# A change to a kernel

A Trainium2 kernel in raw Bass. Each change is traced through the code before it is run; then its result is given, and at the end why.

## The inputs

From the reference program:

~~~python
D_MODEL = 1024
BATCH = 1
SEQ = 512
DEPTH = 1
DEC_BATCH = 1
DEC_SEQ = 32
PAST_LEN = 128
CHUNK = 64
N_HEADS = D_MODEL // 128
HEAD_DIM = 64
V_DIM = 2 * HEAD_DIM
QK_WIDTH = N_HEADS * 2 * HEAD_DIM
V_WIDTH = N_HEADS * V_DIM
ROT_DIM = HEAD_DIM // 4
ROPE_THETA = 500000.0
ATTN_SCALE = HEAD_DIM ** -0.5
Q_BLOCK = 128
POOL_WINDOWS = (2, 4, 8, 16)
N_POOL_GROUPS = 4
POOL_WIDTH = D_MODEL // 2
POOL_GROUP_DIM = POOL_WIDTH // N_POOL_GROUPS
POOL_BUF = max(POOL_WINDOWS) - 1
N_EXPERT_GROUPS = 4
EXPERTS_PER_GROUP = 4
N_EXPERTS = N_EXPERT_GROUPS * EXPERTS_PER_GROUP
EXPERT_TOP_K = 2
EXPERT_HIDDEN = D_MODEL // 2
IN_WIDTH = POOL_WIDTH + 2 * QK_WIDTH + V_WIDTH + 2 * D_MODEL
IN_SPLITS = (POOL_WIDTH, POOL_WIDTH + QK_WIDTH, POOL_WIDTH + 2 * QK_WIDTH, POOL_WIDTH + 2 * QK_WIDTH + V_WIDTH)
RMS_EPS = 1e-6
kernel_name = 'hybrid_pool_diffattn_hiermoe_stream_step'
~~~

The reference program's inputs, by name, type and shape:

~~~text
x_prompt: float32 [1, 512, 1024]
x_sample: float32 [1, 32, 1024]
cache_k: float32 [1, 1, 128, 8, 128]
cache_v: float32 [1, 1, 128, 8, 128]
state_pool: float32 [1, 1, 15, 512]
norm_mix_g: float32 [1, 1024]
w_in: float32 [1, 1024, 5632]
b_gate: float32 [1, 2048]
lambda_q1: float32 [1, 64]
lambda_k1: float32 [1, 64]
lambda_q2: float32 [1, 64]
lambda_k2: float32 [1, 64]
subln_g: float32 [1, 128]
pool_w: float32 [1, 4, 128, 128]
pool_scale: float32 [1, 512]
w_pool_branch: float32 [1, 512, 1024]
w_attn_branch: float32 [1, 1024, 1024]
w_out: float32 [1, 1024, 1024]
norm_ffn_g: float32 [1, 1024]
w_router_group: float32 [1, 1024, 4]
b_router_group: float32 [1, 4]
w_router_expert: float32 [1, 4, 1024, 4]
b_router_expert: float32 [1, 4, 4]
w_expert_gate: float32 [1, 16, 1024, 512]
w_expert_up: float32 [1, 16, 1024, 512]
w_expert_down: float32 [1, 16, 512, 1024]
final_norm_g: float32 [1024]
~~~

## The kernel

This version passes the check below. Parts that the changes do not touch are left out, as marked.

~~~python
import math
from contextlib import ExitStack
import concourse.bass as bass
import numpy as np
from concourse import mybir
F32 = mybir.dt.float32
F32R = mybir.dt.float32r
I32 = mybir.dt.int32
ALU = mybir.AluOpType
ACT = mybir.ActivationFunctionType
AX = mybir.AxisListType
P = 128
D = 1024
KD = D // P
SEQ, DEC, PAST = 512, 32, 128
TOK = SEQ + DEC
HALF = TOK // 2
NT = 5
LAST = P - DEC
HEADS, HD, CHUNK = 8, 64, 64
ORDER = (0, 1, 2, 4, 3)
POOLW, NG, GD, BUF = 512, 4, 128, 15
WINDOWS = (2, 4, 8, 16)
EPS = 1e-6
SCALE = HD ** -0.5
LAM_INIT = 0.8 - 0.6 * math.exp(-0.3 * 0)
ROT, THETA = 16, 500000.0
EXPERTS, EG, EPG, HID = 16, 4, 4, 512
Q0, GATE0 = POOLW, POOLW + 3 * D
NEG = -1e30
CLAMP, SQ_SCALE, MAP_SCALE = 2.0 ** 100, 2.0 ** -40, 2.0 ** -9
TILES_PER_EXPERT = -(-TOK // P)
ROWS = TILES_PER_EXPERT * EXPERTS
TILE_COLS = TILES_PER_EXPERT + 1
TAIL = 2
NO_ROW = 1024
UP_BANKS = (1, 7)
UW = BUF + SEQ + BUF + DEC
US = BUF + SEQ + BUF
SLOT = 1024
RA, S, RM = 4, 4, 24
C_ID, C_COS, C_SIN, C_INV, C_TRI, C_ONE = 0, 128, 288, 448, 508, 636
C_IOTA, C_VAL, C_LIST, C_STEP, C_TILE, C_NONE, C_SLOT, C_W = (
# ... lines 44 to 71 left out
def build(nc, a, o):
    base0 = nc.sbuf_base
    base0 = (base0 + 63) // 64 * 64
    K = 1024
    ends = [0]
    def at(name, off, shape, dt=F32):
        n = int(np.prod(shape[1:])) * 4
        ends[0] = max(ends[0], off + n)
        return nc.alloc_sbuf_tensor_at(name, shape, dt, offset=base0 + off)
    def region(off):
        pos = [off]
        def take(name, shape, dt=F32):
            t = at(name, pos[0], shape, dt)
            pos[0] += (int(np.prod(shape[1:])) * 4 + 31) // 32 * 32
            return t
        take.pos = pos
        return take
    with ExitStack() as ctx:
        sem = lambda n: ctx.enter_context(nc.semaphore(n))
# ... lines 91 to 104 left out
        rsx = small("rsx", [P, NT])
# ... lines 106 to 123 left out
        kept = small("kept", [P, NT], I32)
# ... lines 125 to 127 left out
        HR = 58 * K + 64
# ... lines 129 to 131 left out
        E = [hr("E0", [P, 2, 384]), hr("E1", [P, 2, 512])]
# ... lines 133 to 184 left out
        U = at("U", 153 * K, [P, NG, UW])
# ... lines 186 to 203 left out
        item_hot = at("item_hot", 195 * K, [P, 2, NT, TILE_COLS, EXPERTS], F32R)
        fy = at("fy", 99 * K, [P, NT, D])
        ob = at("ob", 139 * K, [P, NT, D])
        fsq = at("fsq", 159 * K, [P, 2, D])
        sq15 = at("sq15", 167 * K, [P, D])
        gb = at("gb", 203 * K, [P, D])
        rot = at("rot", 203 * K, [P, 4, 160])
        fin = at("fin", 203 * K + 160, [P, NT, HEADS])
# ... lines 212 to 216 left out
        ps = ctx.enter_context(nc.psum_tensor("ps", [P, 8, 512], F32))
        h2d = nc.dram_tensor("h2_rows", [TOK, D], F32, kind="Internal").ap()
        acc_rows = nc.dram_tensor("sum_rows", [TOK, D], F32, kind="Internal").ap()
        id_in, cst_in, w_small, x_in = sem("id_in"), sem("cst_in"), sem("w_small"), [sem(f"x_in{t}") for t in range(NT)]
        raw_in = [sem(f"raw_in{i}") for i in range(RA)]
        raw_h = [sem(f"raw_head{i}") for i in range(RA)]
        hi_done, lo_done, mm_done = sem("hi_done"), sem("lo_done"), sem("mm_done")
        dch, ach = sem("dve_chain"), sem("act_chain")
        ms_done, rt_done, xn_done, xt_mm, xt_hi, xt_lo = (sem(n) for n in (
            "ms_done", "root_done", "xn_done", "xt_mm", "xt_hi", "xt_lo"))
        st_in, st_mm, st_ev, pad_done = sem("state_in"), sem("state_mm"), sem("state_ev"), sem("pad_done")
        last_mm, ws_act, ws_dve, pool_done, dh_done, dl_done = (sem(n) for n in (
            "last_mm", "ws_act", "ws_dve", "pool_done", "pool_hi", "pool_lo"))
        out_done, lam_s, lam_e, lam_done = sem("out_done"), sem("lam_sums"), sem("lam_exp"), sem("lam_done")
        acc_mm, acc_ev, rope_done, vhi_done, vlo_done, ckv_in, kv_out = (sem(n) for n in (
            "acc_mm", "acc_ev", "rope_done", "vhi_done", "vlo_done", "ckv_in", "kv_out"))
        tr_mm, tr_hi, tr_lo, sc_mm, nb_done, exp_done, am_done, ta_mm, ath_done, atl_done, av_mm, av_ev = (
            sem(n) for n in ("tr_mm", "tr_hi", "tr_lo", "sc_mm", "nb_done", "exp_done", "am_done", "ta_mm",
                             "ath_done", "atl_done", "av_mm", "av_ev"))
        sq_done, cl_done, an_done, at_mm, at_hi, at_lo = sem("sq_done"), sem("clamp_done"), sem("an_done"), sem("at_mm"), sem("at_hi"), sem("at_lo")
        ab_sum, ab_hi, ab_lo, o_mm, o_ev = (sem(n) for n in (
            "ab_sum", "ab_hi", "ab_lo", "o_mm", "o_ev"))
        gb_in, h2_done, h2_mm, h2_ev, lg_mm, gd_done, ge_done, sel_done, pos_mm, hot_done, ls_mm, id_done, xg_clear = (
            sem(n) for n in ("gain_in", "h2_done", "h2_mm", "h2_ev", "lg_mm", "gd_done", "ge_done",
                             "sel_done", "pos_mm", "hot_done", "list_mm", "id_done", "xg_clear"))
        eps_done, warm_chain, dec_done = sem("eps_done"), sem("warm_chain"), sem("dec_done")
        cum_done, gb_mm, gb_ev, gate_done = sem("cum_done"), sem("gate_mm"), sem("gate_ev"), sem("gate_done")
        sp_go, pl_mm, pa_half = sem("sp_go"), sem("pool_map"), sem("pool_branch_half")
        m_raw = [sem(f"m_raw{i}") for i in range(RM)]
        m_hi, m_lo, m_mm, p_go, xg_mm, xg_hi, xg_lo = (sem(n) for n in (
            "m_hi", "m_lo", "m_mm", "pool_go", "xg_mm", "xg_hi", "xg_lo"))
        si_done, hid_done, hid_mm, hid_hi, hid_lo, y_ev = (sem(n) for n in (
            "silu_done", "hid_done", "hid_mm", "hid_hi", "hid_lo", "y_ev"))
        g_in = [sem(f"gather_in{i}") for i in range(2)]
        y_out = [sem(f"y_out{i}") for i in range(2)]
        Y0 = (3 * 16, 2 * 16)
        EXTRA = (ROWS - EXPERTS) // 2
        LAST_SQUARES = 4 * NT + 1
        eps_added = sem("eps_added")
        fy_in = [sem(f"fy_in{i}") for i in range(NT)]
        f_out, f_rt, f_done = (sem(n) for n in ("f_out", "f_root", "f_done"))
        ids_done, f_late = sem("ids_done"), sem("f_late")
        acc_in, wgt_done, lw_mm, lw_done = sem("acc_in"), sem("wgt_done"), sem("lw_mm"), sem("lw_done")
        y15_sum, rs15, y15_done = sem("last_sum"), sem("last_scale"), sem("last_done")
        g_ch, s_ch = sem("gather_copy"), sem("scatter_copy")
        id_m = cst[:, C_ID:C_ID + P]
        col = lambda t: slice(P * t, P * t + P) if t < 4 else slice(TOK - P, TOK)
        w_in = a["w_in"][0]
        def columns(w, c0, rows0, rows=4):
            return w[rows0 * P:(rows0 + rows) * P, c0:c0 + 256].rearrange("(k p) n -> p k n", p=P)
        ws, jobs = [], []
        def job(stage, i, views):
            jobs.append((stage, i, list(range(len(ws), len(ws) + len(views)))))
            ws.extend(views)
        for i in range(2):
            job("u", i, [columns(w_in, 256 * i, 4 * q) for q in range(2)])
        for i in range(4):
            job("gA", i, [columns(w_in, GATE0 + 256 * i, 4 * q) for q in range(2)])
            if i == 2:
                job("pl", 1, [a["pool_w"][0].rearrange("g c e -> c g e")])
                jobs.insert(len(jobs) - 2, ("pl", 0, [len(ws) - 1]))
            if i == 3:
                jobs.append(("last", 0, []))
        for i in range(4):
            job("pA", i, [columns(a["w_pool_branch"][0], 256 * i, 0)])
        H0 = len(ws)
        GB0 = H0 + 4 * HEADS
        AB0 = GB0 + 8
        O0 = AB0 + 8
        NCH = O0 + 8
        LAST_ROWS, MAP = (next(j for j, (s, i, _) in enumerate(jobs) if (s, i) == v) for v in (("last", 0), ("pl", 1)))
        act_jobs = [j for j, (s, _, _) in enumerate(jobs) if s != "pA"]
        dve_jobs = [j for j, (s, _, _) in enumerate(jobs) if s in ("pl", "pA")]
        count = lambda js, j: sum(1 for v in js if v <= j)
        WH = 768
        FINAL = (0, 4, 1, 2, 3)
        AT_BANKS = (0, 2, 4, 6, 4)
        LAST_TILE = ORDER[-1]
        HALVES = (slice(0, HD), slice(HD, P))
        X_BANKS, FIRST_SPLITS = (4, 0, 6, 2, 4), (-1, 0, 1, 2, 3)
        U_CUT = 2 * P
        U_HALVES = (slice(0, U_CUT), slice(U_CUT, TOK))
        GATE_BLOCKS = {1: (2,), 3: (3,), 5: (4,)}
        IDLE = (3, 2, 20, 12, 24, 0)
        def words(n):
            if n < H0:
                return 512 if n == jobs[MAP][2][0] else SLOT
            return WH if n < GB0 else SLOT
        def later_source(n):
            if n < AB0:
                m, q = divmod(n - GB0, 2)
                return columns(w_in, GATE0 + D + 256 * m, 4 * q)
            if n < O0:
                m, q = divmod(n - AB0, 2)
                return columns(a["w_attn_branch"][0], 256 * m, 4 * q)
            m, q = divmod(n - O0, 4)
            return a["w_out"][0][2 * P * q:2 * P * (q + 1), 512 * m:512 * (m + 1)].rearrange("(k p) n -> p k n", p=P)
        def head_source(h, k):
            return w_in[P * k:P * (k + 1), Q0:Q0 + 3 * D].rearrange(
                "p (s h c) -> p s h c", s=3, h=HEADS)[:, :, h, :]
        def arrival(n):
            return raw_in[n % RA], 16 * sum(1 for m in range(n + 1) if m % RA == n % RA and not H0 <= m < GB0)
        def raw_view(n, src):
            d = rawA[:, n % RA, 0:words(n)]
            return d.rearrange("p (k n) -> p k n", k=src.shape[1])
# ... lines 322 to 324 left out
        def split_slot(n):
            if n < O0:
                return wh[:, n % S, :], wl[:, n % S, :]
            m, q = divmod(n - O0, 4)
            if q < 2:
                sl = (O0 + 2 * m + q) % S
                return wh[:, sl, :], wl[:, sl, :]
            return woh[m][:, q - 2, :], wol[m][:, q - 2, :]
        block = ctx.enter_context(nc.Block())
        @block.sync
        def _(sp):
            xp, xs = a["x_prompt"][0], a["x_sample"][0]
            sp.dma_start(x[:, 0, :], xp[0:P]).then_inc(x_in[0], 16)
            def load(n, src):
                if n >= RA:
                    sp.wait_ge(lo_done, n - RA + 1)
                sp.dma_start(raw_view(n, src), src).then_inc(raw_in[n % RA], 16)
            for t in range(1, 4):
                sp.dma_start(x[:, t, :], xp[t * P:(t + 1) * P]).then_inc(x_in[t], 16)
            sp.dma_start(x[0:LAST, 4, :], xp[SEQ - LAST:SEQ]).then_inc(x_in[4], 16)
            sp.dma_start(x[LAST:P, 4, :], xs).then_inc(x_in[4], 16)
            for n in range(4):
# ... lines 347 to 367 left out
            def load_head(n, h, q):
                sp.wait_ge(lo_done, n - RA + 1)
                sp.sem_inc(sp_go, 1)
                for k in range(2):
                    d = rawA[:, (H0 + q) % RA, 384 * k:384 * k + 384].rearrange("p (s c) -> p s c", s=3)
                    sp.dma_start(d, head_source(h, 2 * q + k)).then_inc(raw_h[(H0 + q) % RA], 16)
# ... lines 374 to 394 left out
            def head_out(g):
                sp.wait_ge(rope_done, g + 1)
                sp.sem_inc(sp_go, 1)
                for j, (dp, ds) in enumerate(((new_k, new_ks), (new_v, new_vs))):
                    c = slice(P * (j + 1), P * (j + 2))
                    sp.dma_start(dp[:, g, :].rearrange("(t p) c -> p t c", p=P), qkv[:, 0:4, c]).then_inc(kv_out, 16)
                    sp.dma_start(ds[:, g, :], qkv[LAST:P, 4, c]).then_inc(kv_out, 16)
# ... lines 402 to 411 left out
            sp.wait_ge(an_done, 1)
            sp.dma_start(gb[:], a["norm_ffn_g"][0].partition_broadcast(P)).then_inc(gb_in, 16)
            def moe_load(slot, e, c):
                d = rawM[:, slot, :]
                if c < 4:
                    sp.dma_start(d.rearrange("p (k n) -> p k n", k=2), moe_src[0][e, 2 * P * c:2 * P * (c + 1), :].rearrange(
                        "(k p) n -> p k n", p=P)).then_inc(m_raw[slot], 16)
                elif c < 8:
                    half, q = divmod(c - 4, 2)
                    sp.dma_start(d.rearrange("p (k n) -> p k n", k=4),
                                 moe_src[1][e, 4 * P * q:4 * P * (q + 1), 256 * half:256 * (half + 1)].rearrange(
                                     "(k p) n -> p k n", p=P)).then_inc(m_raw[slot], 16)
                else:
                    sp.dma_start(d, moe_src[2][e, P * (c - 8):P * (c - 7), :]).then_inc(m_raw[slot], 16)
# ... lines 426 to 434 left out
            def start_sums(i):
                t = ORDER[i]
                sp.wait_ge(o_ev, NT + i + 1)
                dst, r = (acc_rows[t * P:(t + 1) * P], slice(0, P)) if t < 4 else (acc_rows[SEQ:TOK], slice(LAST, P))
                sp.dma_start(dst, x[r, t, :]).then_inc(acc_in, 16)
# ... lines 440 to 446 left out
            sp.wait_ge(h2_done, NT)
            sp.dma_start(gb[:], a["final_norm_g"].partition_broadcast(P)).then_inc(gb_in, 16)
            for par in range(2):
                sp.wait_ge(y_out[par], Y0[par])
# ... lines 451 to 453 left out
            def next_load(slot, e, c, n):
                sp.wait_ge(m_lo, n - RM + 1)
                sp.sem_inc(sp_go, 1)
                moe_load(slot, e, c)
# ... lines 458 to 469 left out
            pairs = sp.snap(more * EXTRA + EXPERTS // 2)
            sp.wait_ge(m_lo, 24 * pairs - 12)
            sp.wait_ge(y_out[0], 16 * pairs + Y0[0])
            for t in range(4):
                sp.dma_start(fy[:, t], acc_rows[P * t:P * (t + 1)]).then_inc(fy_in[t], 16)
                if t == 0:
                    sp.dma_start(fy[LAST:P, 4], acc_rows[SEQ:TOK]).then_inc(fy_in[4], 16)
                    sp.wait_ge(g_in[0], 16 * pairs + 16)
            for j, t in enumerate(FINAL[:3]):
                dst, r = (o["y_prompt"][0, t * P:(t + 1) * P], slice(0, P)) if t < 4 else (o["y_sample"][0], slice(LAST, P))
                sp.wait_ge(f_done, j + 1)
                sp.dma_start(dst, ob[r, t, :]).then_inc(f_out, 16)
            sp.wait_ge(f_out, 16 * 3)
            sp.wait_ge(f_late, 16 * 2)
            sp.wait_ge(kv_out, 64 * HEADS)
            sp.wait_ge(y_out[1], 16 * pairs + Y0[1] + 16)
        @block.gpsimd
        def _(pool):
            def gather(i, par, c=None):
                c = i if c is None else c
                pool.tensor_copy(idn[:, par:par + 1], idi[:, bass.ds(c, 1)]).then_inc(g_ch, 1)
                pool.wait_ge(g_ch, i - 1)
                pool.sem_inc(p_go, 1)
                fetch(par, idn[:, par:par + 1])
            def fetch(par, rows):
                pool.indirect_dma_start(xg[:, par, :], None, h2d[:, :], bass.IndirectOffsetOnAxis(ap=rows, axis=0),
                                        bounds_check=TOK - 1, oob_is_err=False).then_inc(g_in[par], 16)
            def scatter(i, ip, par, c=None):
                c = i if c is None else c
                pool.tensor_copy(ydn[:, par:par + 1], idi[:, bass.ds(c, 1)]).then_inc(s_ch, 1)
                pool.wait_ge(s_ch, i + 1)
                pool.sem_inc(p_go, 1)
                pool.wait_ge(y_ev, 2 * i + 3)
                pool.sem_inc(p_go, 1)
                pool.wait_ge(y_out[1 - par], 16 * ip + Y0[1 - par] + 16 * par)
                pool.sem_inc(p_go, 1)
                pool.indirect_dma_start(acc_rows[:, :], bass.IndirectOffsetOnAxis(ap=ydn[:, par:par + 1], axis=0),
                                        yb[:, par, :], None, bounds_check=TOK - 1, oob_is_err=False,
                                        compute_op=ALU.add).then_inc(y_out[par], 16)
            for i, t in enumerate(ORDER):
                pool.wait_ge(h2_done, i + 1)
                if t < 4:
                    pool.dma_start(h2d[t * P:(t + 1) * P], hb[:, i % 2, :]).then_inc(y_out[i % 2], 16)
                else:
                    pool.dma_start(h2d[SEQ:TOK], hb[LAST:P, i % 2, :]).then_inc(y_out[i % 2], 16)
            pool.wait_ge(o_mm, 2 * NT)
            pool.wait_ge(sel_done, 1)
# ... lines 517 to 519 left out
                pool.wait_ge(y_out[par], Y0[par])
            pool.wait_ge(id_done, 1)
            for par in range(2):
                fetch(par, idi[:, par:par + 1])
            pool.wait_ge(acc_in, 16 * NT)
            pool.wait_ge(id_done, 1)
            more = pool.value_load(over[0:1, 0:1], min_val=0, max_val=1)
            def pair(ip, ahead=None):
                for par in range(2):
                    i = 2 * ip + par
                    c = None if ahead is None else ahead + par
                    pool.wait_ge(xg_mm, i + 2)
                    pool.sem_inc(p_go, 1)
                    gather(i + 2, par, c)
                    scatter(i, ip, par)
            with pool.Fori(0, EXPERTS // 2 - 2) as ip:
                pair(ip)
            pair(EXPERTS // 2 - 2, pool.snap(more * -2 * EXTRA + ROWS - 2))
            with pool.If(more > 0):
                with pool.Fori(EXPERTS // 2 - 1, ROWS // 2 - 1) as ip:
                    pair(ip)
            ip = pool.snap(more * EXTRA + EXPERTS // 2 - 1)
            pool.wait_ge(xg_mm, 2 * ip + 2)
            pool.sem_inc(p_go, 1)
            scatter(2 * ip, ip, 0, ROWS - 2)
            pool.wait_ge(y_out[0], 16 * ip + Y0[0] + 16)
            pool.sem_inc(p_go, 1)
            pool.indirect_dma_start(xg[:, 0, :], None, acc_rows[:, :],
                                    bass.IndirectOffsetOnAxis(ap=idi[:, ROWS - 1:ROWS], axis=0),
                                    bounds_check=TOK - 1, oob_is_err=False).then_inc(g_in[0], 16)
            pool.wait_ge(ids_done, 1)
            pool.wait_ge(f_out, 16 * 3)
            pool.wait_ge(y15_done, 2)
            pool.indirect_dma_start(o["y_prompt"][0], bass.IndirectOffsetOnAxis(ap=idi[:, ROWS - 1:ROWS], axis=0),
                                    yb[:, 0, :], None, bounds_check=SEQ - 1, oob_is_err=False).then_inc(y_out[1], 16)
            pool.indirect_dma_start(o["y_sample"][0], bass.IndirectOffsetOnAxis(ap=ids[:], axis=0),
                                    yb[:, 0, :], None, bounds_check=DEC - 1, oob_is_err=False).then_inc(y_out[1], 16)
            for j in (3, 4):
                t = FINAL[j]
                pool.wait_ge(f_done, j + 1)
                pool.indirect_dma_start(o["y_prompt"][0], bass.IndirectOffsetOnAxis(ap=kept[:, ORDER.index(t):ORDER.index(t) + 1], axis=0),
                                        ob[:, t, :], None, bounds_check=SEQ - 1, oob_is_err=False).then_inc(f_late, 16)
        @block.scalar
        def _(act):
            def hi(n, w=None):
                if H0 <= n < GB0:
                    act.wait_ge(raw_h[n % RA], 32 * ((n - H0) // 4 + 1))
                else:
                    act.wait_ge(*arrival(n))
                if n >= O0:
                    m, q = divmod(n - O0, 4)
                    if q < 2:
                        act.wait_ge(mm_done, O0 - 3 + 2 * m + q)
                    elif m == 0:
                        act.wait_ge(at_mm, NT)
                    else:
                        act.wait_ge(mm_done, O0)
                elif n >= S:
                    act.wait_ge(mm_done, n - S + 1)
                w = words(n)
                nc.scalar.activation(split_slot(n)[0][:, 0:w], rawA[:, n % RA, 0:w], ACT.Copy).then_inc(hi_done, 1)
            split = [0]
            def split_to(n):
                while split[0] <= n:
                    hi(split[0])
                    split[0] += 1
            def root(rows, t, scratch, done, src=x):
                roots[0] += 1
                nc.scalar.activation(scratch, src[rows, t, :], ACT.Square, accum_out=rsx[rows, t:t + 1]).then_inc(ach, 1)
                act.wait_ge(ach, roots[0])
                nc.scalar.activation(rsx[rows, t:t + 1], rsx[rows, t:t + 1], ACT.Sqrt, scale=1.0 / D,
                                     bias=eps[rows]).then_inc(done, 1)
            roots, every, warms = [0], slice(0, P), [0]
            def warm(function):
                warms[0] += 1
                if warms[0] > 1:
                    act.wait_ge(warm_chain, warms[0] - 1)
                nc.scalar.activation(warmed[:], eps[:], function).then_inc(warm_chain, 1)
            act.dma_start(cst[:, C_ID:C_ID + P], a["cst"][:, C_ID:C_ID + P]).then_inc(id_in, 16)
            act.dma_start(gb[:], a["norm_mix_g"][0].partition_broadcast(P)).then_inc(gb_in, 16)
            act.wait_ge(eps_done, 1)
            warm(ACT.Sqrt)
            def mean_square(t):
                act.wait_ge(x_in[t], 16 if t < 4 else 32)
                root(every, t, sq[:, t % 2, :], rt_done)
            def rows_hi(t):
                act.wait_ge(xt_mm, t + 1)
                b, n0, c0 = X_BANKS[t], P if t < 4 else DEC, P * t
                v = ps[:, b:b + 2, :].rearrange("p b (k n) -> p b k n", k=4)[:, :, :, P - n0:P]
                if t == 4:
                    nc.scalar.activation(dec_hi.rearrange("p (b k) n -> p b k n", b=2), v, ACT.Copy)
                nc.scalar.activation(hTh[:, :, c0:c0 + n0].rearrange("p (b k) n -> p b k n", b=2), v,
                                     ACT.Copy).then_inc(xt_hi, 1)
# ... lines 613 to 620 left out
            act.wait_ge(pad_done, 1)
            nc.scalar.activation(U[:, :, BUF + SEQ:US], ps[:, 6, :].rearrange("p (g n) -> p g n", g=4)[:, :, 0:BUF],
                                 ACT.Copy).then_inc(st_ev, 1)
            act.wait_ge(lam_s, 1)
            nc.scalar.activation(lame[:], lame[:], ACT.Exp).then_inc(lam_e, 1)
            act.wait_ge(w_small, 15 * 16)
            for j, (stage, i, chunks) in enumerate(jobs):
# ... lines 628 to 639 left out
                if stage == "u":
                    early, late = (ps[:, b + 2 * h:b + 2 * h + 2, :] for h in range(2))
                    n1 = SEQ - U_CUT
                    nc.scalar.activation(U[:, 2 * i:2 * i + 2, BUF:BUF + U_CUT], early[:, :, 0:U_CUT], ACT.Copy)
                    nc.scalar.activation(U[:, 2 * i:2 * i + 2, BUF + U_CUT:BUF + SEQ], late[:, :, 0:n1], ACT.Copy)
                    nc.scalar.activation(U[:, 2 * i:2 * i + 2, US:UW], late[:, :, n1:n1 + DEC], ACT.Copy).then_inc(ws_act, 1)
                elif stage == "gA":
# ... lines 647 to 661 left out
            def hi_head(q, n, rnd, w=WH):
                sl = (H0 + q) % S
                if w == WH:
                    act.wait_ge(raw_h[sl], 32 * (rnd + 1))
                else:
                    act.wait_ge(*arrival(n))
                act.wait_ge(mm_done, n - S + 1)
                nc.scalar.activation(wh[:, sl, 0:w], rawA[:, sl, 0:w], ACT.Copy).then_inc(hi_done, 1)
            def evacuate(h, tiles=range(NT)):
                for t in tiles:
                    if t < 4:
                        act.wait_ge(acc_mm, 4 * h + t + 1)
                    else:
                        act.wait_ge(mm_done, H0 + 4 * h + 4)
                    if t == 0 and not (isinstance(h, int) and h == 0):
                        act.wait_ge(kv_out, 64 * h)
                        act.wait_ge(tr_lo, 2 * h)
                        act.wait_ge(vlo_done, h)
                    nc.scalar.activation(qkv[:, t, :], ps[:, t, 0:384], ACT.Copy).then_inc(acc_ev, 1)
            def square(g, t):
                act.wait_ge(cl_done, 2 * g + (1 if t < 3 else 2))
                nc.scalar.activation(clamped[:, t, :], clamped[:, t, :], ACT.Square, scale=SQ_SCALE,
                                     accum_out=ssb[:, t, bass.ds(g, 1)]).then_inc(sq_done, 1)
            def step(g, s, split_next=None, early=None):
                if s < NT and not (isinstance(g, int) and g == 0):
# ... lines 687 to 736 left out
            def gate_block(b):
                if b % 2:
                    act.wait_ge(mm_done, GB0 + b + 1)
                else:
                    act.wait_ge(gb_mm, b // 2 + 1)
                nc.scalar.activation(gate[:, b, :].rearrange("p (h n) -> p h n", h=2),
                                     ps[:, 2 * (b % 2):2 * (b % 2) + 2, 0:HALF], ACT.Copy).then_inc(gb_ev, 1)
# ... lines 744 to 747 left out
            def head(h, w_next=WH):
                n = H0 + 4 * h
                first = isinstance(h, int) and h == 1
                if not first:
                    step(h - 2, NT)
                hi_head(2, n + 2, h)
                if not first:
                    step(h - 2, NT + 1)
                attend(h - 1, lambda k: hi_head(k % 4, n + k, h + k // 4, WH if k == 3 else w_next),
                       early=lambda: evacuate(h, (0,)))
                evacuate(h, range(1, NT))
# ... lines 759 to 794 left out
            for m in range(4):
                split_to(AB0 + 2 * m + (4 if m < 3 else 5))
                act.wait_ge(ab_sum, m + 1)
                nc.scalar.activation(mh[:, 2 * m:2 * m + 2, :], mA[:, 2 * m:2 * m + 2, :], ACT.Copy).then_inc(ab_hi, 1)
            nc.scalar.activation(decm_hi, mA[:, :, SEQ:TOK], ACT.Copy).then_inc(ab_hi, 1)
            split_to(NCH - 1)
            def m_hi_split(n, par, c, rnd, first=False):
                slot = 12 * par + c
                act.wait_ge(m_raw[slot], 16 * (rnd + 1))
                if first:
                    act.wait_ge(o_mm, NT if c < 2 else 2 * NT)
                else:
                    act.wait_ge(m_mm, n - S + 2)
                nc.scalar.activation(wh[:, (c + 1) % S, :], rawM[:, slot, :], ACT.Copy).then_inc(m_hi, 1)
            for s in range(2 * NT):
# ... lines 810 to 822 left out
                if m:
                    act.wait_ge(ach, roots[0])
                    act.wait_ge(eps_added, 1)
                    nc.scalar.activation(rsx[:, i:i + 1], ssx[:, t, 1:2], ACT.Sqrt, bias=ssx[:, t, 0:1]).then_inc(rt_done, 1)
                if s in (NT + 1, NT + 2):
                    m_hi_split(s - NT - 1, 0, s - NT - 1, 0, first=True)
# ... lines 829 to 832 left out
            def first_rows_hi():
                for b in range(2):
                    act.wait_ge(xg_mm, b + 1)
                    nc.scalar.activation(xh[:, 4 * b:4 * b + 4, :], ps[:, 2 + b, :].rearrange("p (k n) -> p k n", k=4),
                                         ACT.Copy).then_inc(xg_hi, 1)
            def rows_hi(i, par):
                act.wait_ge(xg_mm, i + 2)
                nc.scalar.activation(xh[:].rearrange("p (b k) n -> p b k n", b=2),
                                     ps[:, 2:4, :].rearrange("p b (k n) -> p b k n", k=4), ACT.Copy).then_inc(xg_hi, 1)
            def item(ip, par, row=None, final=False):
                i = 2 * ip + par
                n0 = 24 * ip + 12 * par
                row = bass.ds(i, 1) if row is None else slice(row, row + 1)
                def ahead(c):
                    if final and c >= 12:
                        return
                    if c < 12:
                        m_hi_split(n0 + c, par, c, ip)
                    else:
                        m_hi_split(n0 + c, 1 - par, c - 12, ip + par)
# ... lines 853 to 885 left out
            def finish(ip):
                item(ip, 0, ROWS - 2)
                item(ip, 1, final=True)
                def final_root(j):
                    t = FINAL[j]
                    r = every if t < 4 else slice(LAST, P)
                    act.wait_ge(fy_in[t], 16)
                    root(r, t, fsq[r, j % 2, :], f_rt, fy)
                act.wait_ge(m_lo, 24 * ip + 19)
                for j in range(NT):
                    final_root(j)
                for b in range(2):
                    hs = slice(512 * b, 512 * b + 512)
                    act.wait_ge(y15_sum, b + 1)
                    roots[0] += 1
                    nc.scalar.activation(sq15[:, hs], yb[:, 1, hs], ACT.Square, accum_out=sum15[:, b:b + 1]).then_inc(ach, 1)
                act.wait_ge(rs15, 1)
                act.wait_ge(ach, roots[0])
                nc.scalar.activation(root15[:], sum15[:, 1:2], ACT.Sqrt, scale=1.0 / D, bias=sum15[:, 0:1]).then_inc(f_rt, 1)
                act.wait_ge(rs15, 2)
                nc.scalar.activation(yb[:, 0, 0:512], xg[:, 1, 0:512], ACT.Copy, scale=root15[:]).then_inc(y15_done, 1)
# ... lines 907 to 916 left out
        def _(dve):
            V = nc.vector
            links = [0]
            def link(ins, base=0):
                links[0] += 1
                ins.then_inc(dch, 1)
                dve.wait_ge(dch, base + links[0])
            def lo(n):
                dve.wait_ge(hi_done, n + 1)
                w = words(n)
                h, l = split_slot(n)
                V.tensor_tensor(l[:, 0:w], rawA[:, n % RA, 0:w], h[:, 0:w].bitcast(F32),
                                ALU.subtract).then_inc(lo_done, 1)
            split = [0]
            def split_to(n):
                while split[0] <= n:
                    lo(split[0])
                    split[0] += 1
# ... lines 935 to 939 left out
            V.memset(idi[:, ROWS:ROWS + 2], 0)
            dve.wait_ge(gb_in, 16)
            def rows_lo(t, b):
                n0, c0 = P if t < 4 else DEC, P * t
                v = ps[:, b:b + 2, :].rearrange("p b (k n) -> p b k n", k=4)[:, :, :, P - n0:P]
                oh = hTh[:, :, c0:c0 + n0].bitcast(F32).rearrange("p (b k) n -> p b k n", b=2)
                ol = hTl[:, :, c0:c0 + n0].rearrange("p (b k) n -> p b k n", b=2)
                return v, oh, ol
            def normalise(t):
                dve.wait_ge(rt_done, t + 1)
                link(V.reciprocal(rsx[:, t:t + 1], rsx[:, t:t + 1]))
                if t >= 2:
                    dve.wait_ge(xt_mm, t - 1)
                V.scalar_tensor_tensor(out=xn[:, t % 2, :], in0=x[:, t, :], scalar=rsx[:, t:t + 1], in1=gb[:],
                                       op0=ALU.mult, op1=ALU.mult).then_inc(xn_done, 1)
# ... lines 955 to 1029 left out
            def lo_head(q, n, w=WH):
                sl = (H0 + q) % S
                dve.wait_ge(hi_done, n + 1)
                V.tensor_tensor(wl[:, sl, 0:w], rawA[:, sl, 0:w], wh[:, sl, 0:w].bitcast(F32),
                                ALU.subtract).then_inc(lo_done, 1)
            per_head = 3 + 5 * NT
            per_tail = 4
            def clamp(g, part, lk):
                tiles = slice(0, 3) if part == 0 else slice(3, NT)
                dve.wait_ge(av_ev, NT * g + (3 if part == 0 else NT))
                dve.wait_ge(sq_done, NT * (g + 1))
                lk(V.tensor_tensor(att[:, tiles, g, :], att[:, tiles, g, :], clamped[:, tiles, :], ALU.add))
                V.tensor_scalar(clamped[:, tiles, :], att[:, tiles, g, :], CLAMP, -CLAMP, ALU.min,
                                ALU.max).then_inc(cl_done, 1)
# ... lines 1044 to 1070 left out
            def join_sample(g):
                dve.wait_ge(acc_ev, NT * (g + 1))
                V.tensor_tensor(qkv[LAST:P, 4, :], ps[2 * DEC:LAST, 4, 0:384], qkv[LAST:P, 4, :],
                                ALU.add).then_inc(dec_done, 1)
# ... lines 1075 to 1172 left out
            dve.wait_ge(ab_lo, 4)
            V.tensor_copy(decm_lo, ml[:, :, SEQ:TOK].bitcast(F32)).then_inc(ab_lo, 1)
            split_to(NCH - 1)
            def add_half(s):
                m, i = divmod(s, NT)
                t, hs = ORDER[i], slice(512 * m, 512 * m + 512)
                dve.wait_ge(o_mm, s + 1)
                if t < 4:
                    V.tensor_tensor(x[:, t, hs], ps[:, s % 4, :], x[:, t, hs], ALU.add).then_inc(o_ev, 1)
                else:
                    link(V.tensor_tensor(x[LAST:P, t, hs], ps[2 * DEC:LAST, s % 4, :], x[LAST:P, t, hs], ALU.add))
                    V.tensor_tensor(x[LAST:P, t, hs], ps[LAST:P, s % 4, :], x[LAST:P, t, hs], ALU.add).then_inc(o_ev, 1)
            def row_scale(i):
                dve.wait_ge(o_ev, NT + i + 1)
                dve.wait_ge(rt_done, NT + 2 + i)
                link(V.reciprocal(rsx[:, i:i + 1], rsx[:, i:i + 1]))
            def normal_rows(i, scaled=False):
                t = ORDER[i]
                if not scaled:
                    row_scale(i)
                if i >= 2:
                    dve.wait_ge(y_out[i % 2], 16 * (i // 2))
                V.scalar_tensor_tensor(out=hb[:, i % 2, :], in0=x[:, t, :], scalar=rsx[:, i:i + 1], in1=gb[:],
                                       op0=ALU.mult, op1=ALU.mult).then_inc(h2_done, 1)
            def m_lo_split(c):
                dve.wait_ge(m_hi, c + 1)
                sl = (c + 1) % S
                V.tensor_tensor(wl[:, sl, :], rawM[:, c, :], wh[:, sl, :].bitcast(F32), ALU.subtract).then_inc(m_lo, 1)
            bc = lambda r, n: r.unsqueeze(2).broadcast_to([P, NT, n])
            raw = lambda bank: ps[:, bank, 0:NT * 20].rearrange("p (t n) -> p t n", t=NT)
# ... lines 1203 to 1205 left out
            V.tensor_scalar(ssx[:, :, 0], ssx[:, :, 0], EPS, None, ALU.add).then_inc(eps_added, 1)
            dve.wait_ge(gb_in, 32)
            for i in range(NT):
                if i == NT - 1:
# ... lines 1210 to 1230 left out
            def first_max(src, n, m, onehot, scratch):
                link(V.tensor_reduce(m, src, AX.X, ALU.max))
                link(V.tensor_tensor(scratch, src, bc(m, n), ALU.is_equal))
                link(V.tensor_tensor(scratch, scratch, iota[:, :, 0:n], ALU.mult))
                link(V.tensor_reduce(rt[:, 15, :], scratch, AX.X, ALU.min))
                link(V.tensor_tensor(onehot, iota[:, :, 0:n], bc(rt[:, 15, :], n), ALU.is_equal))
# ... lines 1237 to 1273 left out
            link(V.scalar_tensor_tensor(out=keep[:], in0=keep[:], scalar=float(4 * NO_ROW),
                                        in1=cst[:, C_LIST:C_LIST + NT], op0=ALU.mult, op1=ALU.add))
            V.tensor_scalar(kept[:], keep[:], float(NO_ROW), None, ALU.add)
            V.tensor_tensor(rt[:, 8:12, :].rearrange("p g t -> p t g"), gl, bc(gmax, EG), ALU.subtract)
            V.tensor_tensor(rt[:, 12, :], m2, m1, ALU.subtract).then_inc(gd_done, 1)
# ... lines 1279 to 1283 left out
            link(V.tensor_tensor(rt[:, 4, :], rt[:, 4, :], rt[:, 3, :], ALU.mult))
            link(V.reciprocal(rt[:, 4, :], rt[:, 4, :]))
            link(V.tensor_copy(wgt[:, :, 0], rt[:, 4, :]))
            link(V.tensor_tensor(wgt[:, :, 1], rt[:, 4, :], rt[:, 12, :], ALU.mult))
# ... lines 1288 to 1296 left out
            dve.wait_ge(id_done, 1)
            link(V.tensor_scalar(ids[:], idi[:, ROWS - 1:ROWS], -float(SEQ), 2.0, ALU.add, ALU.mult))
            V.tensor_scalar(ids[:], ids[:], 1, None, ALU.logical_shift_right).then_inc(ids_done, 1)
            def item(ip, par, final=False):
                i = 2 * ip + par
                n0 = 24 * ip + 12 * par
                def ahead(c):
                    if final and c >= 12:
                        return
                    slot = (12 * par + c) % RM
                    dve.wait_ge(m_hi, n0 + c + 1)
                    sl = (c + 1) % S
                    V.tensor_tensor(wl[:, sl, :], rawM[:, slot, :], wh[:, sl, :].bitcast(F32),
                                    ALU.subtract).then_inc(m_lo, 1)
                for c in range(3, 7):
                    ahead(c)
                def hidden(half):
                    hs = slice(256 * half, 256 * half + 256)
                    if half == 0:
                        dve.wait_ge(si_done, i + 1)
                    dve.wait_ge(m_mm, n0 + 2 * half + 7)
                    V.tensor_tensor(hid[:, hs], ps[:, UP_BANKS[half], 0:256], hsl[:, hs], ALU.mult).then_inc(hid_done, 1)
                def hidden_lo(half):
                    hs = slice(256 * half, 256 * half + 256)
                    kk = slice(2 * half, 2 * half + 2)
                    dve.wait_ge(hid_hi, 2 * i + half + 1)
                    V.tensor_tensor(hl[:, kk, :], ps[:, 4, hs].rearrange("p (k n) -> p k n", k=2),
                                    hh[:, kk, :].bitcast(F32), ALU.subtract).then_inc(hid_lo, 1)
# ... lines 1325 to 1338 left out
                    ahead(c)
            def rows(i):
                dve.wait_ge(xg_hi, i + 2)
                V.tensor_tensor(xl[:].rearrange("p (b k) n -> p b k n", b=2),
                                ps[:, 2:4, :].rearrange("p b (k n) -> p b k n", k=4),
                                xh[:].bitcast(F32).rearrange("p (b k) n -> p b k n", b=2), ALU.subtract).then_inc(xg_lo, 2)
            m_lo_split(2)
            dve.sem_inc(hid_done, 1)
            for b in range(2):
                dve.wait_ge(xg_hi, b + 1)
                ks = slice(4 * b, 4 * b + 4)
                V.tensor_tensor(xl[:, ks, :], ps[:, 2 + b, :].rearrange("p (k n) -> p k n", k=4), xh[:, ks, :].bitcast(F32),
                                ALU.subtract).then_inc(xg_lo, 1)
            dve.wait_ge(lw_mm, 1)
            V.tensor_copy(lw[:], ps[:, 4, ROWS:2 * ROWS]).then_inc(lw_done, 1)
            more = dve.value_load(over[0:1, 0:1], min_val=0, max_val=1)
            with dve.Fori(0, EXPERTS // 2 - 1) as ip:
                for par in range(2):
                    item(ip, par)
            def finish(ip):
                item(ip, 0)
                item(ip, 1, final=True)
                def final_rows(j):
                    t = FINAL[j]
                    r = slice(0 if t < 4 else LAST, P)
                    dve.wait_ge(f_rt, j + 1)
                    link(V.reciprocal(rsx[r, t:t + 1], rsx[r, t:t + 1]))
                    V.scalar_tensor_tensor(out=ob[r, t, :], in0=fy[r, t, :], scalar=rsx[r, t:t + 1], in1=gb[r],
                                           op0=ALU.mult, op1=ALU.mult).then_inc(f_done, 1)
                dve.wait_ge(gb_in, 48)
                for j in range(3):
                    final_rows(j)
                dve.wait_ge(g_in[0], 16 * ip + 32)
                for b in range(2):
                    hs = slice(512 * b, 512 * b + 512)
                    dve.wait_ge(m_mm, 24 * ip + 24 + b)
                    V.scalar_tensor_tensor(out=yb[:, 1, hs], in0=ps[:, 5 + b, :], scalar=lw[:, ROWS - 1:ROWS], in1=xg[:, 0, hs],
                                           op0=ALU.mult, op1=ALU.add).then_inc(y15_sum, 1)
                dve.wait_ge(y15_sum, 2)
                link(V.tensor_tensor(xg[:, 1, :], yb[:, 1, :], gb[:], ALU.mult))
                dve.wait_ge(ach, LAST_SQUARES)
                V.tensor_scalar(sum15[:, 0:1], sum15[:, 0:1], 1.0 / D, EPS, ALU.mult, ALU.add).then_inc(rs15, 1)
                dve.wait_ge(f_rt, NT + 1)
                V.reciprocal(root15[:], root15[:]).then_inc(rs15, 1)
                dve.wait_ge(rs15, 2)
                V.tensor_scalar(yb[:, 0, 512:D], xg[:, 1, 512:D], root15[:], None, ALU.mult).then_inc(y15_done, 1)
                for j in range(3, NT):
                    final_rows(j)
            counted = links[0]
            with dve.If(more < 1):
                finish(EXPERTS // 2 - 1)
            with dve.Else():
                with dve.Fori(EXPERTS // 2 - 1, ROWS // 2 - 1) as ip:
                    for par in range(2):
                        item(ip, par)
                links[0] = counted
                finish(ROWS // 2 - 1)
        @block.tensor
        def _(pe):
            T = nc.tensor
            def three(out, sh, sl, mh_, ml_, start, stop, **kw):
                T.matmul(out, sh, mh_, start=start, stop=False, **kw)
                T.matmul(out, sh, ml_, start=False, stop=False, **kw)
                return T.matmul(out, sl, mh_, start=False, stop=stop, **kw)
            def turn_rows(t):
                pe.wait_ge(xn_done, t + 1)
                if t >= 4:
                    pe.wait_ge(xt_lo, t - 3)
                for k in range(KD):
                    ins = T.transpose(ps[:, X_BANKS[t] + k // 4, P * (k % 4):P * (k % 4 + 1)],
                                      xn[:, t % 2, P * k:P * k + P], id_m)
                ins.then_inc(xt_mm, 1)
            pe.wait_ge(id_in, 16)
            for t in range(NT - 1):
                turn_rows(t)
            def stationary(chunk_ids, banks, rhs_h, rhs_l, k_first, k_last):
                k = k_first
                for n in chunk_ids:
# ... lines 1417 to 1428 left out
            def pool_columns(i, banks, k, h):
                n, tc = jobs[i][2][k // 4], U_HALVES[h]
                pe.wait_ge(lo_done, n + 1)
                for c in range(2):
                    wc = slice(256 * (k % 4) + P * c, 256 * (k % 4) + P * (c + 1))
                    ins = three(ps[:, banks + 2 * h + c, 0:tc.stop - tc.start], wh[:, n % S, wc], wl[:, n % S, wc],
                                hTh[:, k, tc], hTl[:, k, tc], k == 0, k == KD - 1)
                if h and k % 4 == 3:
                    ins.then_inc(mm_done, 1)
# ... lines 1438 to 1452 left out
            for j, (stage, i, chunks) in enumerate(jobs):
# ... lines 1454 to 1474 left out
                elif stage == "last":
                    for k, c1 in enumerate((BUF + SEQ, UW)):
                        for g in range(NG):
                            ins = T.transpose(ps[:, b + k, P * g:P * g + P], U[:, g, c1 - P:c1], id_m)
# ... lines 1479 to 1491 left out
                def tile(j, t):
                    sl, wc = H0 % S, slice(384 * j, 384 * j + 384)
                    if t < 4:
                        return three(ps[:, t, 0:384], hTh[:, j, col(t)], hTl[:, j, col(t)], wh[:, sl, wc], wl[:, sl, wc],
                                     j == 0, False)
                    both = dec[:, 2 * DEC * j:2 * DEC * j + P]
                    T.matmul(ps[:, t, 0:384], both, wh[:, sl, wc], start=j == 0, stop=False)
                    return T.matmul(ps[:, t, 0:384], both, wl[:, sl, wc], start=False, stop=False)
# ... lines 1500 to 1564 left out
            def turn_probs(g, t):
                pe.wait_ge(am_done, NT * g + t + 1)
                if t:
                    pe.wait_ge(av_ev, NT * g + t)
                for kb in range(t + 1 if t < 4 else 2):
                    ins = T.transpose(ps[:, 7, P * kb:P * kb + P], E[t % 2][:, 0, P * kb:P * kb + P], id_m)
                ins.then_inc(ta_mm, 1)
            def values(g, t):
                pe.wait_ge(atl_done, NT * g + t + 1)
                vs = range(t + 1) if t < 4 else (4, NT)
                for kb, v in enumerate(vs):
                    T.matmul(ps[:, 7, 0:2 * P], ath[:, kb, :], vv[:, v], start=kb == 0, stop=False)
                    ins = T.matmul(ps[:, 7, 0:P], atl[:, kb, :], vv[:, v, 0, :], start=False, stop=kb == len(vs) - 1)
                ins.then_inc(av_mm, 1)
            def attend_step(g, s):
                if s >= 2:
                    values(g, s - 2)
                if s < NT:
                    scores(g, s)
                if 1 <= s <= NT:
                    turn_probs(g, s - 1)
# ... lines 1586 to 1630 left out
            def values_scores(s):
                values(last, s - 2)
                scores(last, s)
# ... lines 1634 to 1673 left out
            def turn_half(s):
                m, i = divmod(s, NT)
                t = ORDER[i]
                pe.wait_ge(o_ev, s + 1)
                if s >= 2:
                    pe.wait_ge(h2_ev, s - 1)
                for k in range(4):
                    ins = T.transpose(ps[:, 4 + s % 2, P * k:P * k + P], x[:, t, 512 * m + P * k:512 * m + P * k + P], id_m)
                ins.then_inc(h2_mm, 1)
            def logits_half(s):
                m, i = divmod(s, NT)
                pe.wait_ge(h2_ev, s + 1)
                for k in range(4):
                    ins = T.matmul(ps[:, 6 + m, 20 * i:20 * i + 20], h2T[:, 4 * (s % 2) + k, :], wr[:, 4 * m + k, :],
                                   start=k == 0, stop=k == 3)
                ins.then_inc(lg_mm, 1)
            def idle_products(n, bank, one, many):
                for _ in range(n):
                    T.matmul(ps[:, bank, :], one, many, start=True, stop=True)
# ... lines 1693 to 1748 left out
            def gathered(ip, par, i):
                pe.wait_ge(g_in[par], 16 * (ip + 1))
                if isinstance(i, int) and i == 0:
                    for b in range(2):
                        for k in range(4 * b, 4 * b + 4):
                            ins = T.transpose(ps[:, 2 + b, P * (k % 4):P * (k % 4 + 1)], xg[:, par, P * k:P * k + P], id_m)
                        ins.then_inc(xg_mm, 1)
                    return
                pe.wait_ge(xg_lo, 2 * i)
                for k in range(KD):
                    ins = T.transpose(ps[:, 2 + k // 4, P * (k % 4):P * (k % 4 + 1)], xg[:, par, P * k:P * k + P], id_m)
                ins.then_inc(xg_mm, 1)
            def item(ip, par, final=False):
                i = 2 * ip + par
                n0 = 24 * ip + 12 * par
                def up(c):
                    pe.wait_ge(m_lo, n0 + c + 1)
                    rows, width = (2, 512) if c < 4 else (4, 256)
                    bank = 0 if c < 4 else UP_BANKS[(c - 4) // 2]
                    for kk in range(rows):
                        k = rows * (c % 4 if c < 4 else c % 2) + kk
                        wc = slice(width * kk, width * kk + width)
                        ins = three(ps[:, bank, 0:width], xh[:, k, :], xl[:, k, :], wh[:, (c + 1) % S, wc],
                                    wl[:, (c + 1) % S, wc], k == 0, k == KD - 1)
                    ins.then_inc(m_mm, 1)
                def turn_hidden(half):
                    pe.wait_ge(hid_done, 2 * i + half + 2)
                    for k in range(2 * half, 2 * half + 2):
                        ins = T.transpose(ps[:, 4, P * k:P * k + P], hid[:, P * k:P * k + P], id_m)
                    ins.then_inc(hid_mm, 1)
                def down(k, banks=(0, 1)):
                    c = 8 + k
                    pe.wait_ge(m_lo, n0 + c + 1)
                    for b in banks:
                        wc = slice(512 * b, 512 * b + 512)
                        ins = three(ps[:, 5 + b, :], hh[:, k, :], hl[:, k, :], wh[:, (c + 1) % S, wc], wl[:, (c + 1) % S, wc],
                                    k == 0, k == 3)
                    if not (final and k == 2):
                        ins.then_inc(m_mm, 1)
# ... lines 1788 to 1822 left out
            def finish(ip):
                item(ip, 0)
                item(ip, 1, final=True)
# ... lines 1826 to 1832 left out
_INS = ["x_prompt", "x_sample", "cache_k", "cache_v", "state_pool", "norm_mix_g", "w_in", "b_gate", "lambda_q1",
# ... lines 1834 to 1836 left out
_OUTS = [("y_prompt", (1, SEQ, D)), ("y_sample", (1, DEC, D)),
# ... lines 1838 to 1841 left out
def kernel(**inputs):
# ... lines 1843 to 1849 left out
    for name in _INS + ["cst"]:
        v = arrays[f"in_{name}"]
        a[name] = nc.dram_tensor(f"in_{name}", v.shape, F32, kind="ExternalInput").ap()
    for name, shape in _OUTS:
        o[name] = nc.dram_tensor(f"out_{name}", shape, F32, kind="ExternalOutput").ap()
# ... lines 1855 to 1858 left out
~~~

## The check

Each version is built for the chip and then run in the instruction-level simulator with its race detector on. The run must end, and the outputs must be finite and agree with the reference within bounds. A version can fail by a data race, a semaphore race, a deadlock, NaN or inf, wrong values, a read of memory that it has not written, or a refusal by the build. The simulator fills memory that was never written with NaN and refuses most reads of bytes that still belong to an earlier tile. The race detector takes semaphore waits and drains, with what follows from them, as order. Queue order serves between TensorE's matmuls and transposes, except in the row-tile case below; on another engine it does not order a compute instruction's write after an earlier compute instruction's read, whatever the distance. It also counts as data races, when nothing orders them, two engines on one PSUM bank and 32-partition quadrant, reads included; two matmuls from different row tiles of one tiling mode into one bank and quadrant; and two Pool instructions in which different Q7 cores both read or both write the same 16 partitions, the cores being counted from each operand's start partition. A wait on an engine's compute instruction covers its earlier compute instructions. Most reads of SBUF or PSUM bytes last written under another tensor's name are refused, padding included.

## Change 1, to the kernel above

~~~diff
--- before.py
+++ after.py
@@ -255,7 +255,7 @@
         eps_added = sem("eps_added")
         fy_in = [sem(f"fy_in{i}") for i in range(NT)]
         f_out, f_rt, f_done = (sem(n) for n in ("f_out", "f_root", "f_done"))
-        ids_done, f_late = sem("ids_done"), sem("f_late")
+        ids_done, f_late, f_own = sem("ids_done"), sem("f_late"), sem("f_own")
         acc_in, wgt_done, lw_mm, lw_done = sem("acc_in"), sem("wgt_done"), sem("lw_mm"), sem("lw_done")
         y15_sum, rs15, y15_done = sem("last_sum"), sem("last_scale"), sem("last_done")
         g_ch, s_ch = sem("gather_copy"), sem("scatter_copy")
@@ -547,6 +547,28 @@
             pool.indirect_dma_start(xg[:, 0, :], None, acc_rows[:, :],
                                     bass.IndirectOffsetOnAxis(ap=idi[:, ROWS - 1:ROWS], axis=0),
                                     bounds_check=TOK - 1, oob_is_err=False).then_inc(g_in[0], 16)
+            def own_rows(j):
+                t = FINAL[j]
+                pool.wait_ge(fy_in[t], 16)
+                nc.gpsimd.tensor_tensor(ob[:, t, :], fy[:, t, :], gb[:], ALU.mult).then_inc(f_own, 1)
+            def own_scale(j):
+                t = FINAL[j]
+                pool.wait_ge(f_done, j + 1)
+                pool.wait_ge(f_own, j - 2)
+                nc.gpsimd.tensor_scalar(ob[:, t, :], ob[:, t, :], rsx[:, t:t + 1], None, ALU.mult).then_inc(f_own, 1)
+            def own_store(j):
+                t = FINAL[j]
+                pool.wait_ge(f_own, j)
+                pool.indirect_dma_start(o["y_prompt"][0], bass.IndirectOffsetOnAxis(ap=kept[:, ORDER.index(t):ORDER.index(t) + 1], axis=0),
+                                        ob[:, t, :], None, bounds_check=SEQ - 1, oob_is_err=False).then_inc(f_late, 16)
+            pool.wait_ge(m_lo, 24 * ip + 14)
+            pool.sem_inc(p_go, 1)
+            pool.wait_ge(gb_in, 48)
+            own_rows(3)
+            own_rows(4)
+            own_scale(3)
+            own_store(3)
+            own_scale(4)
             pool.wait_ge(ids_done, 1)
             pool.wait_ge(f_out, 16 * 3)
             pool.wait_ge(y15_done, 2)
@@ -554,11 +576,7 @@
                                     yb[:, 0, :], None, bounds_check=SEQ - 1, oob_is_err=False).then_inc(y_out[1], 16)
             pool.indirect_dma_start(o["y_sample"][0], bass.IndirectOffsetOnAxis(ap=ids[:], axis=0),
                                     yb[:, 0, :], None, bounds_check=DEC - 1, oob_is_err=False).then_inc(y_out[1], 16)
-            for j in (3, 4):
-                t = FINAL[j]
-                pool.wait_ge(f_done, j + 1)
-                pool.indirect_dma_start(o["y_prompt"][0], bass.IndirectOffsetOnAxis(ap=kept[:, ORDER.index(t):ORDER.index(t) + 1], axis=0),
-                                        ob[:, t, :], None, bounds_check=SEQ - 1, oob_is_err=False).then_inc(f_late, 16)
+            own_store(4)
         @block.scalar
         def _(act):
             def hi(n, w=None):
@@ -1366,6 +1384,10 @@
                     V.scalar_tensor_tensor(out=ob[r, t, :], in0=fy[r, t, :], scalar=rsx[r, t:t + 1], in1=gb[r],
                                            op0=ALU.mult, op1=ALU.mult).then_inc(f_done, 1)
                 dve.wait_ge(gb_in, 48)
+                def final_scale(j):
+                    t = FINAL[j]
+                    dve.wait_ge(f_rt, j + 1)
+                    V.reciprocal(rsx[:, t:t + 1], rsx[:, t:t + 1]).then_inc(f_done, 1)
                 for j in range(3):
                     final_rows(j)
                 dve.wait_ge(g_in[0], 16 * ip + 32)
@@ -1374,16 +1396,16 @@
                     dve.wait_ge(m_mm, 24 * ip + 24 + b)
                     V.scalar_tensor_tensor(out=yb[:, 1, hs], in0=ps[:, 5 + b, :], scalar=lw[:, ROWS - 1:ROWS], in1=xg[:, 0, hs],
                                            op0=ALU.mult, op1=ALU.add).then_inc(y15_sum, 1)
+                final_scale(3)
                 dve.wait_ge(y15_sum, 2)
                 link(V.tensor_tensor(xg[:, 1, :], yb[:, 1, :], gb[:], ALU.mult))
+                final_scale(4)
                 dve.wait_ge(ach, LAST_SQUARES)
                 V.tensor_scalar(sum15[:, 0:1], sum15[:, 0:1], 1.0 / D, EPS, ALU.mult, ALU.add).then_inc(rs15, 1)
                 dve.wait_ge(f_rt, NT + 1)
                 V.reciprocal(root15[:], root15[:]).then_inc(rs15, 1)
                 dve.wait_ge(rs15, 2)
                 V.tensor_scalar(yb[:, 0, 512:D], xg[:, 1, 512:D], root15[:], None, ALU.mult).then_inc(y15_done, 1)
-                for j in range(3, NT):
-                    final_rows(j)
             counted = links[0]
             with dve.If(more < 1):
                 finish(EXPERTS // 2 - 1)
~~~

### Trace

1. The hunks, in diff order.
- Hunk 1 adds one semaphore, `f_own`.
- Hunk 2 (Pool) adds `own_rows`, `own_scale` and `own_store`. It then waits on `m_lo` and `gb_in` and makes five calls. These touch `ob[:, t]`, `fy[:, t]`, `gb`, `rsx[:, t]`, `kept`, `f_done`, `fy_in`, `f_own` and `f_late`.
- Hunk 3 (Pool) replaces the old two-store loop by `own_store(4)`.
- Hunk 4 (DVE) adds `final_scale`, which runs a reciprocal on `rsx[:, t]` and increments `f_done`.
- Hunk 5 (DVE) calls it for j = 3 and 4 between the last-item instructions and drops `final_rows(3)` and `final_rows(4)`.

2. Indices. `FINAL = (0, 4, 1, 2, 3)`, so j = 3 is t = 2 and j = 4 is t = 3. Both are full 128-row tiles, so the `[:, t, :]` shapes [128, 1024] match for `ob`, `fy` and `gb`. `kept` is indexed with `ORDER.index(2)` = 2 and `ORDER.index(3)` = 4, as in the removed loop.

3. Names and build. The printed semaphore lists come to about 155 entries, so one more stays below the 256 on the core, of which some are reserved. `tensor_tensor` and `tensor_scalar` on Pool have only F32 SBUF operands, no PSUM, all starting at partition 0. `rsx[:, t:t+1]` is a [P, 1] F32 scalar of the form DVE already uses. No SBUF is added.

4. Is `ob[:, 2]` or `ob[:, 3]` still occupied when Pool writes it early? `ob` starts at 139K with 4K per tile, so t = 2 is 147K to 151K and t = 3 is 151K to 155K. The `rawM` allocation line is left out. However, 24 slots of 4K ending at `item_hot` (195K) would begin at 99K, and `fy`, `ob`, `fsq` and `sq15` all sit on that 4K grid. On that reading the two tiles are slots 12 and 13, the last item's chunks c = 0 and 1, numbered 24*ip+12 and 24*ip+13. `pool.wait_ge(m_lo, 24 * ip + 14)` is met once DVE's split of chunk 24*ip+13 is finished. DVE splits in chunk order, each split after `dve.wait_ge(m_hi, n0 + c + 1)`, so ACT's read is covered too, and ACT itself waited on `m_raw` for the load. The wait is exactly tight on this layout.

5. Is Pool's `ip` the same number? `more * EXTRA + EXPERTS // 2 - 1` is 7 for more = 0 and 32 + 7 = 39 for more = 1, matching DVE's `finish(7)` and `finish(39)`. With ip = 7 the wait is 182 of 192 chunks; with ip = 39 it is 950 of 960. Both values are reached.

6. Are `fy` and `gb` in place? `pool.wait_ge(fy_in[t], 16)` covers SP's load of `fy[:, t]`, one load per semaphore for t = 2 and 3. `gb_in` 48 is the third gain load, which SP issues after `h2_done` reaches NT. ACT also reads `fy` in `final_root`; two reads do not conflict, and no printed line writes `fy` or `gb` afterwards.

7. Could the early waits make a cycle? SP loads `fy[:, 1]` to `fy[:, 3]` only after `g_in[0]` reaches 16*pairs+16 = 16*ip+32. That last increment belongs to Pool's gather from `acc_rows`, issued just before the new block. The last item's rows were already fetched in earlier `pair` calls, so `m_lo` can reach 24*ip+14. Next, `own_scale(3)` needs `f_done` 4: DVE must pass `final_rows(0..2)`, the `g_in[0]` wait, both `m_mm` waits and `f_rt` 4. `f_rt` 1 to 5 come from ACT's five `final_root` calls, which need only `fy_in` and `m_lo`. None of these needs a later Pool instruction.

8. Does `final_scale(4)` hold up the last-item chain? It waits for `f_rt` 5, which ACT issues before its `y15_sum` squares. The DVE instructions after it need `ach`, `f_rt` 6 and `rs15`, all produced by ACT and DVE. `y15_done` therefore reaches 2 without Pool, and Pool's later wait for it ends.

9. The `f_own` counts. Pool issues `own_rows(3)` → 1, `own_rows(4)` → 2, `own_scale(3)` → 3 and `own_scale(4)` → 4. The waits are j-2 = 1 and 2 for the scales and j = 3 and 4 for the stores. Could the value 1 come from `own_rows(4)`? The Trainium skill's TensorE page gives each Q7 core a strict FIFO, and its GPSIMD page says an instruction completes only when all eight cores are done. The second therefore cannot complete ahead of the first. Each in-place scale is ordered after the product it reads, and each store after its scale.

10. Pool's own hazards. The GPSIMD page warns that consecutive Pool instructions are no barrier between cores. Here each core reads and writes the same 16 partitions from start 0, and the dependent pairs carry waits anyway. The stores read `ob`, which nothing overwrites later.

11. `rsx`. ACT's `Sqrt` writes column t and raises `f_rt`. DVE waits j+1, inverts the column in place and raises `f_done`. Pool waits `f_done` j+1 before reading. All five `f_done` increments are on DVE in order, so SP's waits 1 to 3 still mean `final_rows(0..2)` and Pool's 4 and 5 mean the two reciprocals. Dropping `link` there is safe because DVE does not read the result.

12. Links. `finish` now makes two fewer `link` calls, the same in both branches. Each printed `link` waits on its own running total, and `links[0] = counted` still restarts the second branch. ACT's `ach` total, and so `LAST_SQUARES`, is untouched.

13. The moved store. `own_store(3)` now precedes `pool.wait_ge(f_out, 16 * 3)`, so it can run beside SP's stores of tiles 0 and 1 to `y_prompt`. Do they collide? `kept` for t = 2 should name rows 256 to 383 or an index past SEQ-1, which is skipped; the `C_LIST` constants that set this are among the left-out lines. SP's y_prompt stores are rows 0 to 255. If an indirect store counted as the whole tensor, this would be a race. In the version above, though, the last-item store into `y_prompt` and the two kept stores were already issued back to back with no completion wait. That contradicts whole-tensor accounting, since the writes of two DMAs on one queue are not ordered. The last-item store writes rows that `kept` excludes, so it too is disjoint from `own_store(3)`.

14. `kept` itself is written by DVE long before `f_done` 4, and a wait on DVE covers its earlier instructions. SP still waits `f_late` 32: two stores of 16.

15. Values. The result was (fy·rsx)·gb and is now (fy·gb)·rsx, with the reciprocal from the same engine. The difference is rounding only, with moderate magnitudes.

16. Weighing. No certain fault was found. The riskiest new access is Pool's early write of `ob[:, 3]` over slot 13, closed by `pool.wait_ge(m_lo, 24 * ip + 14)` on the inferred 99K base. Next is the early `own_store(3)`, closed by disjoint rows. The forecast is that the version passes, with a data race as the remaining risk.

Verdict before the run: it passes the check (chance of passing: 86 in 100).

### Result

The version passed the check. It also gave the right result on a Trainium2 chip.

## Why change 1 passed

A near version failed with a data race:

~~~text
RaceCondition: Single-core race (core 0)
WRITE(ob_151) without proper synchronization with prior op READ(rawM_131) which is DVE instruction #996, but this WRITE is only synchronized with DVE instructions through #995.
Prior Instruction I-3937 : DVE TensorTensor wait:S[m_hi]>=181 out=[dt.float32r@wl_50_set+1024:[[4096, 128], [1, 1024]]] in=[dt.float32@rawM_131_set+12288:[[24576, 128], [1, 1024]], dt.float32@wh_49_set+1024:[[4096, 128], [1, 1024]]] op=AluOpType.subtract  update:S[m_lo]++1
[cut]
~~~

From that version to this one:

~~~diff
--- before.py
+++ after.py
@@ -555,5 +555,5 @@
                 t = FINAL[j]
                 pool.wait_ge(f_done, j + 1)
-                pool.wait_ge(f_own, 2 * j - 4)
+                pool.wait_ge(f_own, j - 2)
                 nc.gpsimd.tensor_scalar(ob[:, t, :], ob[:, t, :], rsx[:, t:t + 1], None, ALU.mult).then_inc(f_own, 1)
             def own_store(j):
@@ -562,4 +562,6 @@
                 pool.indirect_dma_start(o["y_prompt"][0], bass.IndirectOffsetOnAxis(ap=kept[:, ORDER.index(t):ORDER.index(t) + 1], axis=0),
                                         ob[:, t, :], None, bounds_check=SEQ - 1, oob_is_err=False).then_inc(f_late, 16)
+            pool.wait_ge(m_lo, 24 * ip + 14)
+            pool.sem_inc(p_go, 1)
             pool.wait_ge(gb_in, 48)
             own_rows(3)
~~~

Pool's product now runs during the last item, and `own_rows(3)` and `own_rows(4)` write `ob[:, 2]` and `ob[:, 3]`, bytes that also serve as `rawM` slots. The line that keeps this safe is `pool.wait_ge(m_lo, 24 * ip + 14)`. With ip = 7 it waits for 182, the count after DVE has split chunks 180 and 181 (slots 12 and 13).

The near version lacks that line. It also waits on `f_own` for `2 * j - 4`, which for `own_scale(4)` is 4, a count that only `own_scale(4)` itself could supply; the message does not concern that second difference. Its message names a write of `ob_151` against DVE's read of `rawM_131_set+12288`. 12288 / 1024 is slot 12, and `m_hi>=181` is chunk 24*7+12 = 180. The write was ordered only through #995, the instruction before.

That fits Pool's `fy_in` wait: SP starts those loads after `sp.wait_ge(m_lo, 24 * pairs - 12)`, which is 180 for pairs = 8, so only chunks up to 179 are covered. The message does not name the Pool instruction; it is likely `own_rows(3)`.

The old kernel was protected because DVE wrote these tiles with `final_rows(3)` and `final_rows(4)` only after waits that reach past those reads: `dve.wait_ge(m_mm, 24 * ip + 24 + b)`, and `f_rt`, which ACT raises after `act.wait_ge(m_lo, 24 * ip + 19)`. The deciding rule, which the message applies, is that a write needs synchronization reaching the last reader of its bytes.

The trace in hindsight. The forecast was right. Step 4 decided it: the bytes of `ob[:, 2]` and `ob[:, 3]` are slots 12 and 13, and 24*ip+14 is tight. Its 99K base for `rawM` rested on a left-out line; the near message's slot 12 bears it out. Steps 5 and 7 support it: 182 of 192 or 950 of 960 is reached, and no wait forms a cycle.



Step 13 rested on the unprinted `C_LIST` constants; the pass settles for the checker that the earlier `own_store(3)` is no race beside SP's stores. The run also settles the reordered product of step 15 within the bounds.

To carry over. When a result is moved to another engine and issued earlier, map its output bytes onto every buffer sharing them, and check that the new engine waits for the count of the last reader of the last shared slot, not merely for the arrival of its own inputs.
